# A change to a kernel

A Trainium2 kernel in Tile for eight cores. Each change is traced through the code before it is run; then its result is given, and at the end why.

## The inputs

From the reference program:

~~~python
D_MODEL = 1024
BATCH = 1
SEQ = 512
DEPTH = 4
N_MIXERS = 4
EPS = 1e-6
D_FF = 2816
FFN_CONV = 3
D_RNN = 1280
LRU_BLOCKS = 10
LRU_BLK = D_RNN // LRU_BLOCKS
LRU_CONV = 4
LRU_C = 8.0
D_INNER = 2 * D_MODEL
SSD_HEAD_DIM = 64
SSD_HEADS = D_INNER // SSD_HEAD_DIM
SSD_GROUPS = 4
SSD_HPG = SSD_HEADS // SSD_GROUPS
SSD_STATE = 128
SSD_CONV = 4
SSD_CHUNK = 128
SSD_GN = SSD_GROUPS * SSD_STATE
SSD_CONV_DIM = D_INNER + 2 * SSD_GN
SSD_IN = D_INNER + SSD_CONV_DIM + SSD_HEADS
SWA_HEAD_DIM = 64
SWA_Q_HEADS = D_MODEL // SWA_HEAD_DIM
SWA_KV_HEADS = 4
SWA_GQA = SWA_Q_HEADS // SWA_KV_HEADS
SWA_IN = (SWA_Q_HEADS + 2 * SWA_KV_HEADS) * SWA_HEAD_DIM
WINDOW = 128
SWA_BLOCK = 128
ROPE_THETA = 500000.0
ROT_DIM = SWA_HEAD_DIM // 4
HGRN_EXPAND = 128
HGRN_HEADS = D_MODEL // HGRN_EXPAND
HGRN_DK = HGRN_EXPAND
HGRN_DV = D_MODEL // HGRN_HEADS
HGRN_FD = HGRN_HEADS * HGRN_DK
HGRN_IN = 2 * HGRN_FD + 2 * D_MODEL
HGRN_CHUNK = 64
N_LRU = (DEPTH + 3) // 4
~~~

The reference program's inputs, by name, type and shape, before any split over the cores:

~~~text
x: bfloat16 [1, 512, 1024]
mix_norm: bfloat16 [4, 1024]
ffn_norm: bfloat16 [4, 1024]
ffn_w_up: bfloat16 [4, 1024, 5632]
ffn_conv_w: bfloat16 [4, 3, 5632]
ffn_conv_b: bfloat16 [4, 5632]
ffn_w_down: bfloat16 [4, 2816, 1024]
lru_w_in: bfloat16 [1, 1024, 2560]
lru_conv_w: bfloat16 [1, 4, 1280]
lru_conv_b: bfloat16 [1, 1280]
lru_w_gate: bfloat16 [1, 10, 128, 256]
lru_b_gate: bfloat16 [1, 10, 256]
lru_lambda: bfloat16 [1, 1280]
lru_w_out: bfloat16 [1, 1280, 1024]
ssd_w_in: bfloat16 [1, 1024, 5152]
ssd_conv_w: bfloat16 [1, 4, 3072]
ssd_conv_b: bfloat16 [1, 3072]
ssd_dt_bias: bfloat16 [1, 32]
ssd_a_log: bfloat16 [1, 32]
ssd_d: bfloat16 [1, 32]
ssd_norm: bfloat16 [1, 2048]
ssd_w_out: bfloat16 [1, 2048, 1024]
swa_w_in: bfloat16 [1, 1024, 1536]
swa_q_norm: bfloat16 [1, 64]
swa_k_norm: bfloat16 [1, 64]
swa_sinks: bfloat16 [1, 16]
swa_w_out: bfloat16 [1, 1024, 1024]
hgrn_w_in: bfloat16 [1, 1024, 4096]
hgrn_norm: bfloat16 [1, 128]
hgrn_w_out: bfloat16 [1, 1024, 1024]
hgrn_lower_bounds: bfloat16 [4, 1024]
~~~

## The kernel

This version passes the check below. Parts that the changes do not touch are left out, as marked.

~~~python
# ... lines 1 to 4 stand in the diff
ALL = ("core_a", "core_b", "hbm")
F32 = mybir.dt.float32
BF = mybir.dt.bfloat16
H16 = mybir.dt.float16
ACT = mybir.ActivationFunctionType
ALU = mybir.AluOpType
AX = mybir.AxisListType
# ... lines 12 to 18 stand in the diff
        "ssd_w_out": (None, ALL, None),
        "swa_w_out": (None, ALL, None),
        "hgrn_w_out": (None, ALL, None),
# ... lines 22 to 76 stand in the diff
    with es:
        def pool(name, bufs, **kw):
            return es.enter_context(tc.tile_pool(name=name, bufs=bufs, **kw))
# ... lines 80 to 86 stand in the diff
        psC = pool("psC", 2, space=bass.MemoryType.PSUM)
# ... lines 88 to 92 left out
        x = ins["x"]
# ... lines 94 to 101 stand in the diff
            out=xin[:], in_=x[0].rearrange("(h t) f -> t h f", h=NS)[bass.ds(pid * 32, 32), :, :]
        )
        PN = const.tile([64, 128], BF, name="PN")
# ... lines 105 to 116 left out
        def wtile(name, shape, tag=None, bufs=1):
            return wpool.tile(shape, BF, name=name, tag=tag or name, bufs=bufs)
# ... lines 119 to 134 left out
        for i, nm in ((0, "ffn_conv_w"), (12, "ffn_conv_b")):
# ... lines 136 to 156 left out
        for i, nm in enumerate(("ssd_dt_bias", "ssd_a_log", "ssd_d")):
# ... lines 158 to 164 left out
        selt = nc.inline_tensor(
            np.ascontiguousarray(
                (np.arange(8)[:, None] // 2 == np.arange(8)[None, :] // 2).astype(np.float32) / 512.0
            ),
# ... lines 169 to 176 stand in the diff
            wu = kview(ins["ffn_w_up"][l])
# ... lines 178 to 194 left out
        def ssd_a():
            W["ssdc"] = t = wtile("w_ssdc", [128, 8, 512], "w_in", 2)
            return [
                (t[:, :, 0:256], sw[:, :, bass.ds(pid * 256 + 2048, 256)]),
                (t[:, :, 256:384], sw[:, :, bass.ds(g2 * 128 + 4096, 128)]),
# ... lines 200 to 206 stand in the diff
                (t[:, :, 256:260], sw[:, :, bass.ds(pid * 4 + 5120, 4)]),
# ... lines 208 to 214 stand in the diff
            ]
        def swa_b():
            W["swao"] = o = wtile("w_swao", [128, 1, 1024], "w_o", 2)
# ... lines 218 to 231 left out
        def load(s, part, after, sl=None):
# ... lines 233 to 238 left out
            for dst, src in todo:
                d = nc.sync.dma_start(out=dst, in_=src)
                if after is not None:
                    tc.add_manual_dep(
                        d.ins, after.ins.name,
# ... lines 244 to 261 stand in the diff
        nc.gpsimd.memset(ones256[:], 1.0)
        for h in range(NS):
            ps = psC.tile([128, 256], F32, name="psx", tag="c")
# ... lines 265 to 277 left out
        def diags(name, cols, eng):
# ... lines 279 to 287 stand in the diff
        Aneg = const.tile([128, 4], F32, name="Aneg")
        bro = const.tile([128, 160], F32, name="bro")
        qkw = const.tile([128, 3, 64], F32, name="qkw")
        C = {}
        def setup_ffn():
            nc.vector.memset(prmF[:], 0.0)
            tp = psC.tile([128, 6, 16], BF, name="tpF", tag="c")
            for b in range(2):
                for m in range(3):
                    n = 128 if m < 2 else 96
                    c = 352 * b + 128 * m
                    nc.tensor.transpose(tp[:n, 3 * b + m, :], PF[:, c : c + n], identb[0:16, 0:16])
            for b in range(2):
                nc.vector.tensor_copy(out=prmF[:, 3 * b : 3 * b + 2, :], in_=tp[:, 3 * b : 3 * b + 2, :])
# ... lines 302 to 308 stand in the diff
            nc.scalar.activation(Aneg[:], bro[:, 4:8], ACT.Exp)
            nc.vector.tensor_scalar(Aneg[:], Aneg[:], -1.0, None, ALU.mult)
            hb = const.tile([128, 8], F32, name="hb")
# ... lines 312 to 318 left out
            nc.vector.tensor_scalar(hc[:, 1:2], hc[:, 0:1], -0.5, 0.5, ALU.mult, ALU.add)
            nc.vector.tensor_tensor(out=hc[:, 2:3], in0=hc[:, 0:1], in1=hc[:, 1:2], op=ALU.add)
            for j in range(2):
# ... lines 322 to 328 stand in the diff
        rcv = [const.tile([128, 8, 256], H16, name=f"rcv{i}") for i in range(NR)]
        ssq_all = [const.tile([128, 8, 2], F32, name=f"ssqall{h}") for h in range(2)]
        fin = [HT[0][:, :, 256 * h : 256 * h + 256].bitcast(BF) for h in range(2)]
        shared = [t[:] for t in HT + rcv + ssq_all]
        cc = es.enter_context(
            tc.collective(replica_groups=[list(range(8))], shared_outs=shared, sems=2 * 8 * NS + 4 * NS)
        )
        nsem = [0]
# ... lines 337 to 343 stand in the diff
            if first:
                sqx = work.tile([128, 256], F32, name="sqx", tag="acc1")
                nc.vector.tensor_tensor(out=sqx[:], in0=xres[h][:], in1=xres[h][:], op=ALU.mult)
# ... lines 347 to 353 stand in the diff
            nc.vector.tensor_scalar(ms[:], st[:], EPS, None, ALU.add)
            rs = small.tile([128, 1], F32, name="rs")
# ... lines 356 to 362 stand in the diff
# ... lines 363 to 374 left out
            if gate is not None:
                gate(last)
# ... lines 377 to 388 stand in the diff
                for n in range(2):
                    ps = psB.tile([128, 512], F32, name="pso", tag="b")
                    for i, (l, r) in enumerate(kt):
                        nc.tensor.matmul(
                            ps[:], lhsT=l[:, t::2], rhs=r[:, 512 * n : 512 * n + 512],
                            start=i == 0, stop=i == len(kt) - 1,
                        )
                    o = part[:, 2 * n : 2 * n + 2, t, :]
                    i_ = ps[:].rearrange("p (a b) -> p a b", a=2)
                    if n == 0:
# ... lines 399 to 407 stand in the diff
                rearrange="R (S a) (j f) -> S (j a) R f", sizes=dict(j=8),
            )
            cc.wait_inc(s, inc, acquire=[r[:]])
            return r
        def reduce_in(r, h):
            ps = psC.tile([128, 256], F32, name="psr", tag="c")
# ... lines 414 to 416 left out
        def proj(ps, w, c0, m, src, h):
            for b in range(8):
                nc.tensor.matmul(
                    ps, lhsT=w[:, b, c0 : c0 + m], rhs=src[:, b, 256 * h : 256 * h + 256], start=b == 0, stop=b == 7
                )
        def proj_tok(ps, w, c0, n, src, tok):
            for b in range(8):
                nc.tensor.matmul(
                    ps, lhsT=src[:, b, tok : tok + 128], rhs=w[:, b, c0 : c0 + n], start=b == 0, stop=b == 7
                )
        def conv(ps, dg, nt, ab, h, bias=None, m=128):
            o = HALO + 256 * h - (nt - 1)
            for j in range(nt):
                nc.tensor.matmul(
                    ps, lhsT=dg[:m, j, :m], rhs=ab[:m, o + j : o + j + 256], start=j == 0, stop=j == nt - 1 and bias is None
                )
            if bias is not None:
                nc.tensor.matmul(ps, lhsT=bias, rhs=ones256[:], start=False, stop=True)
        def abh(i, h, m=128):
            return AB[i][:m, :, HALO + 256 * h : HALO + 256 * h + 256]
        def ffn_diags(l):
            return diags("dgF", [prmF[:, 3 * b + m, 3 * l + j : 3 * l + j + 1] for m in range(3) for b in range(2) for j in range(3)], nc.gpsimd)
        def ffn(l, h, src, dg):
            y = work.tile([128, 3, 256], H16, name="ffy")
            def up(m):
                n = 128 if m < 2 else 96
                ps = psA.tile([128, 2, 256], F32, name="psu", tag="a")
# ... lines 444 to 457 stand in the diff
                    out=y[:n, m, :], in0=pv[:n, 0, :], scalar=prmF[:n, m, 12 + l : 13 + l], in1=t[:n],
# ... lines 459 to 475 stand in the diff
            y = work.tile([128, 2, 256], H16, name="lruy")
            px = psA.tile([128, 2, 256], F32, name="psu", tag="a")
# ... lines 478 to 494 stand in the diff
                for j in range(2):
# ... lines 496 to 498 left out
                    nc.tensor.matmul(pg[:, j, :], lhsT=dg[:, 7 * s + 5 + j, :], rhs=ones256[:], start=False, stop=True)
# ... lines 500 to 506 stand in the diff
                nc.scalar.activation(a[:, s, :], tr[s][:, 0, :], ACT.Exp, bias=lk[:, s : s + 1], scale=lk[:, s : s + 1])
# ... lines 508 to 528 left out
            for s in range(2):
                nc.vector.tensor_tensor_scan(
                    out=hs[:, s, :], data0=a[:, s, :], data1=w[:, s, :],
                    initial=(0.0 if h == 0 else lru_state[:, s : s + 1]), op0=ALU.mult, op1=ALU.add,
                )
# ... lines 534 to 541 stand in the diff
        def ssd_diags():
            p = C["prmS"]
# ... lines 544 to 546 left out
# ... lines 547 to 553 stand in the diff
                    proj(ps[:, i, :], w_ssdc, 256 * q + 128 * i, 128, src, h)
# ... lines 555 to 558 left out
            def cv(q):
                pv = psA.tile([128, 2, 256], F32, name="psv", tag="a")
                for i in range(2):
                    u = 5 * (2 * q + i)
# ... lines 563 to 576 stand in the diff
                pz = psA.tile([128, 512], F32, name="psu", tag="a")
                proj_tok(pz[:, 0:260], w_ssdz, 0, 260, src, 256 * h + 128 * c)
# ... lines 579 to 583 left out
            def chunk(c, zt, dr):
# ... lines 585 to 591 left out
                dtA = small.tile([128, 4], H16, name="dtA")
                nc.vector.tensor_tensor(out=dtA[:], in0=dt[:], in1=Aneg[:], op=ALU.mult)
                dtAb = work.tile([128, 4, 128], H16, name="dtAb", tag="w1")
                nc.vector.tensor_copy(out=dtAb[:], in_=dtA[:].unsqueeze(2).to_broadcast([128, 4, 128]))
                tp = psC.tile([128, 3, 128], H16, name="tps", tag="c")
                for i in range(3):
                    nc.tensor.transpose(tp[:, i, :], xs[:, i, ch], ident[:])
                Xt = work.tile([128, 3, 128], H16, name="Xt", tag="h1")
# ... lines 600 to 617 stand in the diff
                nc.scalar.activation(e3[:], pc3[:], ACT.Exp)
# ... lines 619 to 624 left out
                nc.vector.tensor_tensor(
                    out=G[:], in0=LT[:], in1=cb[:].unsqueeze(1).to_broadcast([128, 4, 128]), op=ALU.mult
# ... lines 627 to 633 stand in the diff
                nc.vector.tensor_copy(out=Sb[:], in_=Sst[:])
                yy = psA.tile([128, 2, 4, 64], F32, name="yy", tag="a")
# ... lines 636 to 648 left out
                junk = work.tile([128, 256], BF, name="junk")
                nc.scalar.activation(junk[:], gy[:, c, :], ACT.Square, accum_out=ssq[:, c : c + 1])
# ... lines 651 to 663 stand in the diff
                in1=selrow[:].unsqueeze(1).to_broadcast([128, 2, 8]), op=ALU.mult,
            )
            rs = small.tile([128, 2], F32, name="rs2")
# ... lines 667 to 674 stand in the diff
                tp = psC.tile([128, 2, 128], H16, name="tps", tag="c")
                for i in range(2):
                    nc.tensor.transpose(tp[:, i, :], yn[:, 128 * i : 128 * i + 128], ident[:])
                for i in range(2):
# ... lines 679 to 685 stand in the diff
# ... lines 686 to 688 left out
        def swa(h, src, dg):
            w_swa, w_swao, swamask, swamask0 = W["swa"], W["swao"], C["swamask"], C["swamask0"]
            y = work.tile([128, 256], H16, name="sway", tag="yb")
            def chunk(c):
# ... lines 693 to 699 stand in the diff
                ms = small.tile([128, 3], F32, name="ms3")
                nc.vector.tensor_reduce(out=ms[:], in_=sq[:], axis=AX.X, op=ALU.add)
# ... lines 702 to 704 left out
                nc.vector.tensor_tensor(out=qn[:], in0=qk, in1=ms[:].unsqueeze(2).to_broadcast([128, 3, 64]), op=ALU.mult)
                nc.vector.tensor_tensor(out=qn[:], in0=qn[:], in1=qkw[:], op=ALU.mult)
# ... lines 707 to 724 stand in the diff
                qT = work.tile([64, 2, 128], H16, name="qT")
                nc.scalar.copy(out=qT[:], in_=tp[:, 0:2, :])
# ... lines 727 to 735 stand in the diff
                        sc[:, j, :], lhsT=qT[:, j, :], rhs=KT[:, 128 * b : 128 * b + 256], start=False, stop=j == 1
# ... lines 737 to 750 left out
                nc.vector.tensor_tensor(out=den[:], in0=den[:], in1=esk[:], op=ALU.add)
                nc.vector.reciprocal(out=den[:], in_=den[:])
# ... lines 753 to 766 stand in the diff
                        nc.tensor.matmul(
                            po[64 * j : 64 * j + 64, :], lhsT=VV[:, b + i, :], rhs=pT[:, 2 * j + i, :],
                            start=i == 0, stop=i == 1,
# ... lines 770 to 775 stand in the diff
        Hst = const.tile([128, 128], F32, name="Hst")
        nc.gpsimd.memset(Hst[:], 0.0)
# ... lines 778 to 803 stand in the diff
            nc.vector.tensor_tensor_scan(
                out=cum[:], data0=tb("scanone"), data1=f[:], initial=0.0, op0=ALU.mult, op1=ALU.add
            )
            cum4 = cum[:].rearrange("p (c s) -> p c s", s=64)
# ... lines 808 to 815 stand in the diff
            nc.vector.tensor_tensor(
# ... lines 817 to 824 stand in the diff
                out=d3[:], in0=cum[:].rearrange("p (i s) -> p i s", s=16),
# ... lines 826 to 836 stand in the diff
# ... lines 837 to 842 left out
# ... lines 843 to 849 stand in the diff
                for i in range(4):
                    nc.tensor.matmul(
# ... lines 852 to 867 stand in the diff
                Sb = work.tile([128, 128], H16, name="hSb", tag="Sb")
                nc.vector.tensor_copy(out=Sb[:], in_=Hst[:])
                nc.tensor.matmul(po[r, c // 2, :], lhsT=qe[:, 64 * c : 64 * c + 64], rhs=Sb[:], start=True, stop=False)
                nc.tensor.matmul(po[r, c // 2, :], lhsT=am[r, c // 2, :], rhs=v[r, c // 2, :], start=False, stop=True)
                ds = psC.tile([128, 128], F32, name="hds", tag="c")
                nc.tensor.matmul(ds[:], lhsT=kt[r, c // 2, :], rhs=v[r, c // 2, :], start=True, stop=True)
# ... lines 874 to 882 stand in the diff
                nc.scalar.activation(junk[:, 0:128], o[:, c, :], ACT.Square, accum_out=ss[:, c : c + 1])
# ... lines 884 to 891 stand in the diff
                    out=yn[:, c, :], in0=o[:, c, :], scalar=ss[:, c : c + 1], in1=sg[:, c, :], op0=ALU.mult, op1=ALU.mult
                )
                nc.tensor.transpose(tp[:, c, :], yn[:, c, :], ident[:])
# ... lines 895 to 900 stand in the diff
            pass
# ... lines 902 to 917 left out
# ... lines 918 to 927 stand in the diff
                dgs[1] = ffn_diags(0)
            elif n == 1:
                setup_late()
# ... lines 931 to 943 stand in the diff
                cc.wait_inc(s, inc, acquire=[fin[h]])
                return
# ... lines 946 to 976 stand in the diff
# ... lines 977 to 983 left out
~~~

## The check

Each version is built for the chip and then run in the instruction-level simulator with its race detector on. The run must end, and the outputs must be finite and agree with the reference within bounds. A version can fail by a data race, a semaphore race, a deadlock, NaN or inf, wrong values, a read of memory that it has not written, or a refusal by the build. The simulator fills memory that was never written with NaN and refuses most reads of bytes that still belong to an earlier tile. Tile gives a tile its slot at its first write; tiles of one tag take their slots in the order in which the code first writes them, while other ready work may be reordered; a deadlock over slots is found when the kernel is built.

## Change 1, to the kernel above

~~~diff
--- before.py
+++ after.py
@@ -1,4 +1,5 @@
 import math
+import ml_dtypes
 import numpy as np
 import concourse.bass as bass
 from concourse import mybir
@@ -12,7 +13,8 @@
 EPS = 1e-6
 HALO = 4
 MANUAL = {mybir.EngineType.PE}
-FIN = [(1, 2, 3), (1, 3, 4), (1, 2, 4), (1, 3, 4), (1, 2, 3), (1, 3, 4), (1, 2, 3), (1, 3, 4)]
+A2A, AG = 3.2, 2.9
+LAG = 2
 def input_shard_spec():
     return {
         "ffn_w_down": (None, ALL, None),
@@ -22,55 +24,44 @@
     }
 def _tables():
     p = np.arange(128)
-    blocks = {}
-    blocks["ident"] = np.eye(128)
-    blocks["gsum"] = (p[:, None] % 32 == p[None, :] % 32) / 1024.0
+    fp32, first, late = {}, {}, {}
+    fp32["gsum"] = (p[:, None] % 32 == p[None, :] % 32) / 1024.0
+    first["ident"] = np.eye(128)
     sel = np.zeros((128, 224))
     sel[p[:32], 96 + 16 * (p[:32] % 2) + p[:32] // 2] = 1
-    blocks["sel"] = sel
-    off, cols, n = {}, [], 0
-    for kk, v in blocks.items():
-        off[kk] = (n, v.shape[1])
-        n += v.shape[1]
-        cols.append(v.astype(np.float32))
-    first = np.ascontiguousarray(np.concatenate(cols, 1))
-    first_off, blocks = off, {}
+    first["sel"] = sel
     up = (p[:, None] <= p[None, :]).astype(np.float64)
-    blocks["U"] = up
-    blocks["negU"] = -up
-    blocks["Lst"] = (p[:, None] > p[None, :]).astype(np.float64)
-    blocks["ones"] = np.ones((128, 128))
-    neg = np.where(p[:, None] <= p[None, :], 0.0, -1e30)
-    blocks["ssdmask"] = neg
+    late["U"] = up
+    late["negU"] = -up
+    late["Lst"] = (p[:, None] > p[None, :]).astype(np.float64)
+    late["ones"] = np.ones((128, 128))
+    late["ssdmask"] = np.where(p[:, None] <= p[None, :], 0.0, -1e30)
     prev = np.where(p[None, :] > p[:, None], 0.0, -1e30)
     own = np.where(p[None, :] <= p[:, None], 0.0, -1e30)
-    blocks["swamask"] = np.concatenate([prev, own], 1)
-    blocks["swamask0"] = np.concatenate([np.full((128, 128), -1e30), own], 1)
+    late["swamask"] = np.concatenate([prev, own], 1)
+    late["swamask0"] = np.concatenate([np.full((128, 128), -1e30), own], 1)
     s64 = np.arange(64)
     m64 = (s64[:, None] <= s64[None, :]).astype(np.float64)
-    blocks["hmask"] = np.concatenate([m64, m64], 0)
-    blocks["scanone"] = np.tile((np.arange(256) % 64 != 0).astype(np.float64)[None, :], (128, 1))
+    fl = {}
+    fl["hmask"] = np.concatenate([m64, m64], 0)
+    fl["scanone"] = np.tile((np.arange(256) % 64 != 0).astype(np.float64)[None, :], (128, 1))
     inv = 500000.0 ** (-np.arange(0, 16, 2, dtype=np.float32) / 16)
     ang = np.arange(512, dtype=np.float32)[:, None] * inv[None].astype(np.float32)
     cos = np.cos(ang).reshape(4, 128, 8).transpose(1, 0, 2)
     sin = np.sin(ang).reshape(4, 128, 8).transpose(1, 0, 2)
-    blocks["cos"] = np.concatenate([cos, cos], 2).reshape(128, 64)
-    blocks["sin"] = np.concatenate([-sin, sin], 2).reshape(128, 64)
-    off, cols, n = {}, [], 0
-    for k, v in blocks.items():
-        off[k] = (n, v.shape[1])
-        n += v.shape[1]
-        cols.append(v.astype(np.float32))
-    return first, first_off, np.ascontiguousarray(np.concatenate(cols, 1)), off
-class K:
-    pass
+    fl["cos"] = np.concatenate([cos, cos], 2).reshape(128, 64)
+    fl["sin"] = np.concatenate([-sin, sin], 2).reshape(128, 64)
+    packed = []
+    for blocks, dt in ((fp32, np.float32), (first, ml_dtypes.bfloat16), (late, ml_dtypes.bfloat16), (fl, np.float32)):
+        off, n = {}, 0
+        for name, v in blocks.items():
+            off[name] = (n, v.shape[1])
+            n += v.shape[1]
+        packed.append((np.ascontiguousarray(np.concatenate(list(blocks.values()), 1).astype(np.float32).astype(dt)), off))
+    return packed
 def kernel(tc, ins, outs):
     nc = tc.nc
-    k = K()
-    first_np, foff, tab_np, toff = _tables()
-    first_d = nc.inline_tensor(first_np, name="ftab")
-    tab_d = nc.inline_tensor(tab_np, name="ctab")
-    NT = tab_np.shape[1]
+    tables = [(nc.inline_tensor(a, name=f"tab{i}_np"), a.shape[1], off) for i, (a, off) in enumerate(_tables())]
     NS = 2
     import contextlib
     es = contextlib.ExitStack()
@@ -80,7 +71,6 @@
         const = pool("const", 1)
         wpool = pool("w", 1)
         work = pool("work", 2)
-        work1 = pool("work1", 1)
         small = pool("small", 3)
         psA = pool("psA", 4, space=bass.MemoryType.PSUM)
         psB = pool("psB", 2, space=bass.MemoryType.PSUM)
@@ -94,8 +84,9 @@
         warm = const.tile([128, 1], F32, name="warm")
         nc.vector.memset(warm[:], 1.0)
         nc.scalar.activation(warm[:], warm[:], ACT.Ln)
-        ftab = const.tile([128, first_np.shape[1]], F32, name="ftab")
-        nc.scalar.dma_start(out=ftab[:], in_=first_d[:, :])
+        tabs = [const.tile([128, n], F32 if i in (0, 3) else BF, name=f"tab{i}") for i, (_, n, _) in enumerate(tables)]
+        for i in (1, 0):
+            nc.scalar.dma_start(out=tabs[i][:], in_=tables[i][0][:, :])
         xres = [const.tile([128, 256], F32, name=f"xres{h}") for h in range(NS)]
         xin = const.tile([32, NS, 1024], BF, name="xin")
         nc.sync.dma_start(
@@ -169,8 +160,8 @@
             name="seltab",
         )
         nc.sync.dma_start(out=selrow[:], in_=selt[bass.ds(pid, 1), :].rearrange("o c -> (o c)").partition_broadcast(128))
-        tab = const.tile([128, NT], F32, name="tab")
-        nc.sync.dma_start(out=tab[:], in_=tab_d[:, :])
+        for i in (2, 3):
+            nc.sync.dma_start(out=tabs[i][:], in_=tables[i][0][:, :])
         w_up, w_dn = [None] * 4, [None] * 4
         W = {}
         def ffn_groups(l):
@@ -200,7 +191,7 @@
                 (t[:, :, 384:512], sw[:, :, bass.ds(g2 * 128 + 4608, 128)]),
             ]
         def ssd_b():
-            W["ssdz"] = t = wtile("w_ssdz", [128, 8, 260])
+            W["ssdz"] = t = wtile("w_ssdz", [128, 8, 260], "w_z")
             W["ssdo"] = o = wtile("w_ssdo", [128, 2, 1024], "w_o", 2)
             return [
                 (t[:, :, 0:256], sw[:, :, bass.ds(pid * 256, 256)]),
@@ -208,7 +199,7 @@
                 (o[:], ins["ssd_w_out"][0].rearrange("(b p) c -> p b c", p=128)),
             ]
         def swa_a():
-            W["swa"] = t = wtile("w_swa", [128, 8, 256])
+            W["swa"] = t = wtile("w_swa", [128, 8, 256], "w_z")
             return [
                 (t[:, :, 0:128], aw[:, :, bass.ds(pid * 128, 128)]),
                 (t[:, :, 128:192], aw[:, :, bass.ds(g2 * 64 + 1024, 64)]),
@@ -244,18 +235,12 @@
                         mybir.DependencyInfo(mybir.DependencyClass.Sync, mybir.DependencyReason.DATA), reason="pace",
                     )
         def tb(nm):
-            if nm in foff:
-                o, n = foff[nm]
-                return ftab[:, o : o + n]
-            o, n = toff[nm]
-            return tab[:, o : o + n]
-        def bfc(nm, dt=BF):
-            t = const.tile([128, tb(nm).shape[1]], dt, name=f"c_{nm}_{dt.value}")
-            nc.vector.tensor_copy(out=t[:], in_=tb(nm))
-            return t
-        identb = bfc("ident")
-        sel = bfc("sel")
-        ident = bfc("ident", H16)
+            for t, (_, _, off) in zip(tabs, tables):
+                if nm in off:
+                    return t[:, off[nm][0] : off[nm][0] + off[nm][1]]
+        identb, sel = tb("ident"), tb("sel")
+        ident = const.tile([128, 128], H16, name="ident")
+        nc.vector.tensor_copy(out=ident[:], in_=identb)
         mhalf = const.tile([128, 4], F32, name="mhalf")
         nc.vector.memset(mhalf[:], -0.5)
         ones256 = const.tile([128, 256], BF, name="ones256")
@@ -279,9 +264,9 @@
             t = work.tile([128, len(cols), 128], BF, name=name, tag="dg", bufs=2)
             for i, c in enumerate(cols):
                 if eng is nc.vector:
-                    nc.vector.tensor_scalar(t[:, i, :], identb[:], c, None, ALU.mult)
+                    nc.vector.tensor_scalar(t[:, i, :], identb, c, None, ALU.mult)
                 else:
-                    nc.gpsimd.tensor_tensor(out=t[:, i, :], in0=identb[:], in1=c.to_broadcast([128, 128]), op=ALU.mult)
+                    nc.gpsimd.tensor_tensor(out=t[:, i, :], in0=identb, in1=c.to_broadcast([128, 128]), op=ALU.mult)
             return t
         prmF = const.tile([128, 6, 16], F32, name="prmF")
         hc = const.tile([128, 8], F32, name="hc")
@@ -302,7 +287,7 @@
                 nc.vector.tensor_copy(out=prmF[0:96, 3 * b + 2, :], in_=tp[0:96, 3 * b + 2, :])
         def setup_late():
             for nm in ("U", "negU", "Lst", "ones", "ssdmask", "swamask", "swamask0"):
-                C[nm] = bfc(nm)
+                C[nm] = tb(nm)
             C["prmS"] = prmS = rows_to_cols(PS, 27, "prmS")
             nc.vector.tensor_copy(out=bro[:, 0:14], in_=brow[:, 0:14])
             nc.vector.tensor_copy(out=bro[:, 16:144], in_=brow[:, 16:144])
@@ -322,7 +307,7 @@
                 nc.vector.tensor_scalar(qkw[:, j, :], bro[:, 16:80], 0.125, None, ALU.mult)
             nc.vector.tensor_copy(out=qkw[:, 2, :], in_=bro[:, 80:144])
         HT = [const.tile([128, 8, 512], H16, name=f"HT{i}") for i in range(2)]
-        AB = [const.tile([128, 2, HALO + 512], H16, name=f"AB{i}") for i in range(3)]
+        AB = [const.tile([128, 2, HALO + 512], H16, name=f"AB{i}") for i in range(6)]
         for t in AB:
             nc.gpsimd.memset(t[:, :, 0:HALO], 0.0)
         NR = 2
@@ -337,7 +322,6 @@
         def sem():
             nsem[0] += 1
             return cc.sems[nsem[0] - 1]
-        nx = [0]
         def norm_send(gcol, h, dst, gate=None, first=False):
             junk = work.tile([128, 256], BF, name="junk")
             ss = small.tile([128, 1], F32, name="ss")
@@ -347,7 +331,7 @@
                 nc.vector.tensor_reduce(out=ss[:], in_=sqx[:], axis=AX.X, op=ALU.add)
             else:
                 nc.scalar.activation(junk[:], xres[h][:], ACT.Square, accum_out=ss[:])
-            yield
+            yield 1.05, 1.3
             st = psC.tile([128, 1], F32, name="st", tag="c")
             nc.tensor.matmul(st[:], lhsT=tb("gsum"), rhs=ss[:], start=True, stop=True)
             ms = small.tile([128, 1], F32, name="ms")
@@ -356,7 +340,7 @@
             nc.gpsimd.tensor_tensor(out=rs[:], in0=ms[:], in1=mhalf[:, 0:1], op=ALU.pow)
             hb_ = work.tile([128, 256], H16, name="hbn")
             nc.vector.tensor_scalar(hb_[:], xres[h][:], rs[:], None, ALU.mult)
-            yield
+            yield 0.1, 1.5
             tp = psC.tile([128, 2, 128], H16, name="tpn", tag="c")
             for c in range(2):
                 nc.tensor.transpose(tp[:, c, :], hb_[:, 128 * c : 128 * c + 128], ident[:])
@@ -377,12 +361,14 @@
         def rr(gens):
             gens = list(gens)
             while gens:
+                pe, lat = 0.0, 0.0
                 for g in list(gens):
                     try:
-                        next(g)
+                        p_, l_ = next(g)
+                        pe, lat = pe + p_, max(lat, l_)
                     except StopIteration:
                         gens.remove(g)
-                yield
+                yield pe, lat
         def out_proj(kt, h):
             part = work.tile([128, 4, 2, 256], H16, name="part")
             for t in range(2):
@@ -399,9 +385,8 @@
                         nc.scalar.copy(out=o, in_=i_)
                     else:
                         nc.vector.tensor_copy(out=o, in_=i_)
-                yield
-            r = rcv[nx[0] % NR]
-            nx[0] += 1
+                yield 0.3 * len(kt), 0.1
+            r = rcv[h]
             s = sem()
             inc = cc.remote_dma_broadcast_einops(
                 r[:], part[:].rearrange("p q t f -> p (q t f)"), remote_sem=s,
@@ -444,14 +429,14 @@
                 for b in range(2):
                     proj(ps[:n, b, :], w_up[l], 352 * b + 128 * m, n, src, h)
                 if m == 1:
-                    nc.vector.tensor_copy(out=abh(m, h, n), in_=ps[:n])
+                    nc.vector.tensor_copy(out=abh(3 + m, h, n), in_=ps[:n])
                 else:
-                    nc.scalar.copy(out=abh(m, h, n), in_=ps[:n])
+                    nc.scalar.copy(out=abh(3 + m, h, n), in_=ps[:n])
             def act(m):
                 n = 128 if m < 2 else 96
                 pv = psA.tile([128, 2, 256], F32, name="psv", tag="a")
                 for b in (1, 0):
-                    conv(pv[:n, b, :], dg[:, 6 * m + 3 * b : 6 * m + 3 * b + 3, :], 3, AB[m][:, b, :], h, m=n)
+                    conv(pv[:n, b, :], dg[:, 6 * m + 3 * b : 6 * m + 3 * b + 3, :], 3, AB[3 + m][:, b, :], h, m=n)
                 t = work.tile([128, 256], H16, name="th")
                 nc.scalar.activation(t[:n], pv[:n, 1, :], ACT.Silu, bias=prmF[:n, 3 + m, 12 + l : 13 + l])
                 nc.vector.scalar_tensor_tensor(
@@ -459,17 +444,17 @@
                     op0=ALU.add, op1=ALU.mult,
                 )
             up(0)
-            yield
+            yield 2.0, 0.0
             up(1)
-            yield
+            yield 2.0, 0.0
             act(0)
-            yield
+            yield 0.8, 0.0
             up(2)
-            yield
+            yield 2.0, 0.0
             act(1)
-            yield
+            yield 0.8, 0.0
             act(2)
-            yield
+            yield 0.8, 1.2
             return [(y[: (128 if m < 2 else 96), m, :], w_dn[l][: (128 if m < 2 else 96), m, :]) for m in range(3)]
         lru_state = const.tile([128, 2], F32, name="lst")
         def lru(h, src, dg):
@@ -478,17 +463,17 @@
             for s in range(2):
                 proj(px[:, s, :], w_lru, 128 * s, 128, src, h)
             nc.vector.tensor_copy(out=abh(0, h), in_=px[:])
-            yield
+            yield 2.0, 0.0
             pgt = psA.tile([128, 2, 256], F32, name="psu", tag="a")
             for s in range(2):
                 proj(pgt[:, s, :], w_lru, 256 + 128 * s, 128, src, h)
-            yield
+            yield 2.0, 0.0
             pv = psA.tile([128, 2, 256], F32, name="psv", tag="a")
             for s in range(2):
                 conv(pv[:, s, :], dg[:, 7 * s : 7 * s + 4, :], 4, AB[0][:, s, :], h, bias=dg[:, 7 * s + 4, :])
             xc = work.tile([128, 2, 256], H16, name="xc", tag="h1")
             nc.scalar.copy(out=xc[:], in_=pv[:])
-            yield
+            yield 1.2, 0.8
             tr = []
             for s in range(2):
                 pg = psA.tile([128, 2, 256], F32, name="psv", tag="a")
@@ -500,7 +485,6 @@
                 t = work.tile([128, 2, 256], F32, name=f"tr{s}", tag="tr")
                 nc.scalar.activation(t[:], pg[:], ACT.Tanh, scale=0.5)
                 tr.append(t)
-            yield
             a = work.tile([128, 2, 256], F32, name="la_", tag="w1")
             m = work.tile([128, 2, 256], F32, name="lm_", tag="w2")
             for s in range(2):
@@ -534,8 +518,7 @@
             if h == 0:
                 nc.vector.tensor_copy(out=lru_state[:], in_=hs[:, :, 255])
             nc.vector.tensor_tensor(out=y[:], in0=hs[:], in1=xg[:], op=ALU.mult)
-            yield
-            yield
+            yield 1.0, 7.0
             return [(y[:, s, :], w_lruo[:, s, :]) for s in range(2)]
         Sst = const.tile([128, 256], F32, name="Sst")
         nc.gpsimd.memset(Sst[:], 0.0)
@@ -547,7 +530,7 @@
         def ssd(h, src, dg):
             w_ssdc, w_ssdz, w_ssdo = W["ssdc"], W["ssdz"], W["ssdo"]
             U, negU, Lst, ones, ssdmask = C["U"], C["negU"], C["Lst"], C["ones"], C["ssdmask"]
-            xs = work1.tile([128, 4, 256], H16, name="ssdx")
+            xs = work.tile([128, 4, 256], H16, name="ssdx", tag="A")
             def up(q):
                 ps = psA.tile([128, 2, 256], F32, name="psu", tag="a")
                 for i in range(2):
@@ -563,14 +546,14 @@
                     conv(pv[:, i, :], dg[:, u : u + 4, :], 4, AB[q][:, i, :], h, bias=dg[:, u + 4, :])
                 nc.scalar.activation(xs[:, 2 * q : 2 * q + 2, :], pv[:], ACT.Silu)
             up(0)
-            yield
+            yield 2.0, 0.0
             up(1)
-            yield
+            yield 2.0, 0.0
             cv(0)
             cv(1)
-            yield
+            yield 2.6, 0.0
             ssq = work.tile([128, 2], F32, name="ssq")
-            gy = work1.tile([128, 2, 256], F32, name="gy")
+            gy = work.tile([128, 2, 256], F32, name="gy", tag="B")
             def hb4(ap):
                 return ap.unsqueeze(2).to_broadcast([128, 4, 64])
             def gates(c):
@@ -600,18 +583,18 @@
                 nc.vector.tensor_copy(out=Xt[:], in_=tp[:])
                 cb = psC.tile([128, 128], F32, name="cb", tag="c")
                 nc.tensor.matmul(cb[:], lhsT=xs[:, 2, ch], rhs=xs[:, 3, ch], start=True, stop=True)
-                yield
+                yield 0.3, 2.0
                 sg = psA.tile([128, 4, 128], F32, name="psu", tag="a")
                 nc.tensor.matmul(
-                    sg[:], lhsT=identb[:], rhs=ssdmask[:].unsqueeze(1).to_broadcast([128, 4, 128]), start=True, stop=False
-                )
-                nc.tensor.matmul(sg[:], lhsT=negU[:], rhs=dtAb[:], start=False, stop=False)
+                    sg[:], lhsT=identb, rhs=ssdmask.unsqueeze(1).to_broadcast([128, 4, 128]), start=True, stop=False
+                )
+                nc.tensor.matmul(sg[:], lhsT=negU, rhs=dtAb[:], start=False, stop=False)
                 for j in range(4):
-                    nc.tensor.matmul(sg[:, j, :], lhsT=dtAb[:, j, :], rhs=U[:], start=False, stop=j == 3)
+                    nc.tensor.matmul(sg[:, j, :], lhsT=dtAb[:, j, :], rhs=U, start=False, stop=j == 3)
                 pc3 = psB.tile([128, 3, 4], F32, name="pc3", tag="b")
-                nc.tensor.matmul(pc3[:, 0, :], lhsT=U[:], rhs=dtA[:], start=True, stop=True)
-                nc.tensor.matmul(pc3[:, 1, :], lhsT=Lst[:], rhs=dtA[:], start=True, stop=True)
-                nc.tensor.matmul(pc3[:, 2, :], lhsT=ones[:], rhs=dtA[:], start=True, stop=True)
+                nc.tensor.matmul(pc3[:, 0, :], lhsT=U, rhs=dtA[:], start=True, stop=True)
+                nc.tensor.matmul(pc3[:, 1, :], lhsT=Lst, rhs=dtA[:], start=True, stop=True)
+                nc.tensor.matmul(pc3[:, 2, :], lhsT=ones, rhs=dtA[:], start=True, stop=True)
                 LT = work.tile([128, 4, 128], F32, name="LT", tag="tr")
                 nc.scalar.activation(LT[:], sg[:], ACT.Exp)
                 e3 = small.tile([128, 3, 4], F32, name="e3")
@@ -627,7 +610,7 @@
                 )
                 xw = work.tile([128, 4, 64], H16, name="xw", tag="h4")
                 nc.vector.tensor_tensor(out=xw[:], in0=xdt[:], in1=hb4(e3[:, 1, :]), op=ALU.mult)
-                yield
+                yield 0.8, 1.8
                 sn = psB.tile([128, 4, 64], F32, name="sn", tag="b")
                 nc.tensor.matmul(sn[:], lhsT=Xt[:, 2, :], rhs=xw[:], start=True, stop=True)
                 Sb = work.tile([128, 256], H16, name="Sb", tag="Sb")
@@ -651,13 +634,13 @@
             zd = []
             for c in range(2):
                 zd.append(gates(c))
-                yield
+                yield 1.1, 0.0
             yield from rr([chunk(c, *zd[c]) for c in range(2)])
             s = sem()
             o = ssq_all[h]
             inc = cc.remote_dma_broadcast_einops(o[:], ssq[:], remote_sem=s, repeat="R p c -> S p R c")
             cc.wait_inc(s, inc, acquire=[o[:]])
-            yield
+            yield 0.0, 5.0
             pr = small.tile([128, 2, 8], F32, name="pr")
             nc.vector.tensor_tensor(
                 out=pr[:], in0=o[:].rearrange("p r c -> p c r"),
@@ -667,8 +650,8 @@
             nc.vector.tensor_reduce(out=rs[:], in_=pr[:], axis=AX.X, op=ALU.add)
             nc.vector.tensor_scalar(rs[:], rs[:], EPS, None, ALU.add)
             nc.gpsimd.tensor_tensor(out=rs[:], in0=rs[:], in1=mhalf[:, 0:2], op=ALU.pow)
-            y = work1.tile([128, 2, 256], H16, name="ssdy")
-            yield
+            y = work.tile([128, 2, 256], H16, name="ssdy", tag="C")
+            yield 0.0, 2.0
             for c in range(2):
                 yn = work.tile([128, 256], H16, name="yn", tag="h5")
                 nc.vector.tensor_scalar(yn[:], gy[:, c, :], rs[:, c : c + 1], None, ALU.mult)
@@ -679,7 +662,7 @@
                     nc.scalar.activation(
                         y[:, i, 128 * c : 128 * c + 128], tp[:, i, :], ACT.Copy, scale=C["prmS"][:, 20 + i : 21 + i]
                     )
-            yield
+            yield 0.6, 0.8
             return [(y[:, i, :], w_ssdo[:, i, :]) for i in range(2)]
         KT = const.tile([64, 128 * 5], H16, name="KT")
         VV = const.tile([128, 5, 64], H16, name="VV")
@@ -693,7 +676,7 @@
                 b = 2 * h + c
                 pq = psA.tile([128, 512], F32, name="psu", tag="a")
                 proj_tok(pq[:, 0:256], w_swa, 0, 256, src, 128 * b)
-                yield
+                yield 1.1, 2.8
                 qk = pq[:, 0:192].rearrange("p (a d) -> p a d", a=3)
                 sq = work.tile([128, 3, 64], F32, name="sq3", tag="acc0")
                 nc.scalar.activation(sq[:], qk, ACT.Square)
@@ -707,18 +690,17 @@
                 qr = work.tile([128, 3, 64], H16, name="qr")
                 nc.scalar.copy(out=VV[:, b + 1, :], in_=pq[:, 192:256])
                 nc.scalar.copy(out=qr[:, :, 16:64], in_=qn[:, :, 16:64])
-                cs_o, sn_o = toff["cos"][0] + 16 * b, toff["sin"][0] + 16 * b
-                cosb = tab[:, cs_o : cs_o + 16].unsqueeze(1).to_broadcast([128, 3, 16])
+                cosb = tb("cos")[:, 16 * b : 16 * b + 16].unsqueeze(1).to_broadcast([128, 3, 16])
                 r1 = small.tile([128, 3, 16], F32, name="r1")
                 r2 = small.tile([128, 3, 16], F32, name="r2")
                 nc.vector.tensor_tensor(out=r1[:], in0=qn[:, :, 0:16], in1=cosb, op=ALU.mult)
                 for j in range(2):
-                    snb = tab[:, sn_o + 8 * j : sn_o + 8 * j + 8].unsqueeze(1).to_broadcast([128, 3, 8])
+                    snb = tb("sin")[:, 16 * b + 8 * j : 16 * b + 8 * j + 8].unsqueeze(1).to_broadcast([128, 3, 8])
                     nc.vector.tensor_tensor(
                         out=r2[:, :, 8 * j : 8 * j + 8], in0=qn[:, :, 8 - 8 * j : 16 - 8 * j], in1=snb, op=ALU.mult
                     )
                 nc.vector.tensor_tensor(out=qr[:, :, 0:16], in0=r1[:], in1=r2[:], op=ALU.add)
-                yield
+                yield 0.0, 0.0
                 tp = psC.tile([64, 3, 128], H16, name="tps3", tag="c")
                 for i in range(3):
                     nc.tensor.transpose(tp[:, i, :], qr[:, i, :], ident[:])
@@ -727,9 +709,9 @@
                 nc.vector.tensor_copy(out=KT[:, 128 * (b + 1) : 128 * (b + 2)], in_=tp[:, 2, :])
                 sc = psA.tile([128, 2, 256], F32, name="psu", tag="a")
                 mk = swamask0 if b == 0 else swamask
-                yield
+                yield 0.2, 0.8
                 nc.tensor.matmul(
-                    sc[:], lhsT=ident[:], rhs=mk[:].unsqueeze(1).to_broadcast([128, 2, 256]), start=True, stop=False
+                    sc[:], lhsT=ident[:], rhs=mk.unsqueeze(1).to_broadcast([128, 2, 256]), start=True, stop=False
                 )
                 for j in range(2):
                     nc.tensor.matmul(
@@ -753,14 +735,14 @@
                 pb = work.tile([128, 2, 256], H16, name="pb", tag="w1")
                 for j in range(2):
                     nc.vector.tensor_scalar(pb[:, j, :], pe[:, j, :], den[:, j : j + 1], None, ALU.mult)
-                yield
+                yield 0.5, 2.8
                 tq = psC.tile([128, 4, 128], H16, name="tpq", tag="c")
                 for j in range(2):
                     for i in range(2):
                         nc.tensor.transpose(tq[:, 2 * j + i, :], pb[:, j, 128 * i : 128 * i + 128], ident[:])
                 pT = work.tile([128, 4, 128], H16, name="pT", tag="w2")
                 nc.vector.tensor_copy(out=pT[:], in_=tq[:])
-                yield
+                yield 0.3, 0.6
                 po = psC.tile([128, 128], F32, name="po", tag="c")
                 for j in range(2):
                     for i in range(2):
@@ -770,6 +752,7 @@
                         )
                 nc.scalar.copy(out=y[:, 128 * c : 128 * c + 128], in_=po[:])
             yield from rr([chunk(c) for c in range(2)])
+            yield 0.0, 0.8
             return [(y[:], w_swao[:, 0, :])]
         km = const.tile([128, 4, 4, 64], BF, name="hkm")
         nc.gpsimd.memset(km[:], 0.0)
@@ -778,26 +761,26 @@
         CAP = 1e17
         def hgrn(h, src, dg):
             w_hg, w_hgo = W["hg"], W["hgo"]
-            v = work1.tile([128, 2, 128], H16, name="hv")
-            sg = work1.tile([128, 2, 128], H16, name="hsg")
+            qk = work.tile([128, 2, 256], F32, name="hqk", tag="A")
+            q, kk = qk[:, 0, :], qk[:, 1, :]
+            mix = work.tile([128, 4, 256], H16, name="hmix", tag="B")
+            v, sg = (mix[:, i, :].rearrange("p (c d) -> p c d", c=2) for i in range(2))
+            qe, ke = mix[:, 2, :], mix[:, 3, :]
             for c in range(2):
                 pv = psA.tile([128, 512], F32, name="psu", tag="a")
                 proj_tok(pv[:, 0:256], w_hg, 256, 256, src, 256 * h + 128 * c)
                 nc.vector.tensor_copy(out=v[:, c, :], in_=pv[:, 0:128])
                 nc.scalar.activation(sg[:, c, :], pv[:, 128:256], ACT.Silu)
-                yield
+                yield 1.1, 0.0
             pq = psA.tile([128, 2, 256], F32, name="psu", tag="a")
             proj(pq[:, 1, :], w_hg, 128, 128, src, h)
             proj(pq[:, 0, :], w_hg, 0, 128, src, h)
-            yield
             t = work.tile([128, 256], F32, name="hth", tag="th")
             nc.scalar.activation(t[:], pq[:, 1, :], ACT.Tanh, scale=0.5)
-            q = work1.tile([128, 256], F32, name="hq")
-            nc.scalar.activation(q[:], pq[:, 0, :], ACT.Copy, scale=128.0 ** -0.5)
+            nc.scalar.activation(q, pq[:, 0, :], ACT.Copy, scale=128.0 ** -0.5)
             f = work.tile([128, 256], F32, name="hf", tag="acc0")
-            kk = work1.tile([128, 256], F32, name="hk")
             nc.vector.tensor_scalar(f[:], t[:], hc[:, 1:2], hc[:, 2:3], ALU.mult, ALU.add)
-            nc.vector.tensor_scalar(kk[:], f[:], -1.0, 1.0, ALU.mult, ALU.add)
+            nc.vector.tensor_scalar(kk, f[:], -1.0, 1.0, ALU.mult, ALU.add)
             nc.vector.tensor_scalar(f[:], f[:], 2.0**-63, None, ALU.max)
             nc.scalar.activation(f[:], f[:], ACT.Ln)
             cum = work.tile([128, 256], F32, name="hcum", tag="acc1")
@@ -808,8 +791,7 @@
             tot = cum4[:, :, 63]
             e1 = work.tile([128, 256], F32, name="he1", tag="w2")
             nc.scalar.activation(e1[:], cum[:], ACT.Exp)
-            qe = work1.tile([128, 256], H16, name="hqe")
-            nc.vector.tensor_tensor(out=qe[:], in0=e1[:], in1=q[:], op=ALU.mult)
+            nc.vector.tensor_tensor(out=qe, in0=e1[:], in1=q, op=ALU.mult)
             et = small.tile([128, 4], F32, name="het")
             nc.vector.tensor_copy(out=et[:], in_=e1[:].rearrange("p (c s) -> p c s", s=64)[:, :, 63])
             d2 = work.tile([128, 4, 64], F32, name="hd2", tag="w1")
@@ -817,8 +799,7 @@
                 out=d2[:], in0=tot.unsqueeze(2).to_broadcast([128, 4, 64]), in1=cum4, op=ALU.subtract
             )
             nc.scalar.activation(d2[:], d2[:], ACT.Exp)
-            ke = work1.tile([128, 256], H16, name="hke")
-            nc.vector.tensor_tensor(out=ke[:], in0=d2[:].rearrange("p c s -> p (c s)"), in1=kk[:], op=ALU.mult)
+            nc.vector.tensor_tensor(out=ke, in0=d2[:].rearrange("p c s -> p (c s)"), in1=kk, op=ALU.mult)
             mid = cum[:].rearrange("p (i s) -> p i s", s=16)[:, :, 7]
             d3 = work.tile([128, 16, 16], F32, name="hd3", tag="w3")
             nc.vector.tensor_tensor(
@@ -826,11 +807,11 @@
                 in1=mid.unsqueeze(2).to_broadcast([128, 16, 16]), op=ALU.subtract,
             )
             nc.scalar.activation(d3[:], d3[:], ACT.Exp)
-            qm = work1.tile([128, 256], BF, name="hqm")
+            qm = work.tile([128, 256], BF, name="hqm", tag="hqm")
             nc.vector.scalar_tensor_tensor(
-                out=qm[:], in0=d3[:].rearrange("p i s -> p (i s)"), scalar=CAP, in1=q[:], op0=ALU.min, op1=ALU.mult
-            )
-            kk4 = kk[:].rearrange("p (c s) -> p c s", s=64)
+                out=qm[:], in0=d3[:].rearrange("p i s -> p (i s)"), scalar=CAP, in1=q, op0=ALU.min, op1=ALU.mult
+            )
+            kk4 = kk.rearrange("p (c s) -> p c s", s=64)
             mid4 = cum4[:, :, 7::16]
             for i in range(4):
                 n = 16 * (i + 1)
@@ -843,7 +824,7 @@
                 nc.vector.scalar_tensor_tensor(
                     out=km[:, i, :, :n], in0=d[:, :, :n], scalar=CAP, in1=kk4[:, :, :n], op0=ALU.min, op1=ALU.mult
                 )
-            yield
+            yield 2.1, 5.5
             at = psC.tile([128, 2, 64], F32, name="hat", tag="c")
             for c in range(4):
                 r = slice(64 * (c % 2), 64 * (c % 2) + 64)
@@ -852,16 +833,16 @@
                         at[r, c // 2, 16 * i : 16 * i + 16], lhsT=km[:, i, c, :],
                         rhs=qm[:, 64 * c + 16 * i : 64 * c + 16 * i + 16], start=True, stop=True,
                     )
-            am = work1.tile([128, 2, 64], H16, name="ham")
+            am = work.tile([128, 2, 64], H16, name="ham", tag="h4")
             nc.vector.tensor_tensor(
                 out=am[:], in0=at[:], in1=tb("hmask").unsqueeze(1).to_broadcast([128, 2, 64]), op=ALU.mult
             )
             tk = psC.tile([128, 2, 128], H16, name="tps", tag="c")
             for c in range(2):
                 nc.tensor.transpose(tk[:, c, :], ke[:, 128 * c : 128 * c + 128], ident[:])
-            kt = work1.tile([128, 2, 128], H16, name="hkt")
+            kt = work.tile([128, 2, 128], H16, name="hkt", tag="h2")
             nc.vector.tensor_copy(out=kt[:], in_=tk[:])
-            yield
+            yield 1.2, 0.8
             po = psB.tile([128, 2, 128], F32, name="hpo", tag="b")
             for c in range(4):
                 r = slice(64 * (c % 2), 64 * (c % 2) + 64)
@@ -874,9 +855,9 @@
                 nc.vector.scalar_tensor_tensor(
                     out=Hst[:], in0=Hst[:], scalar=et[:, c : c + 1], in1=ds[:], op0=ALU.mult, op1=ALU.add
                 )
-                yield
+                yield 0.3, 0.5
             ss = small.tile([128, 2], F32, name="hss")
-            o = work1.tile([128, 2, 128], F32, name="ho")
+            o = work.tile([128, 2, 128], F32, name="ho", tag="C")
             nc.scalar.copy(out=o[:], in_=po[:])
             junk = work.tile([128, 256], BF, name="junk")
             for c in range(2):
@@ -884,8 +865,8 @@
             nc.vector.tensor_scalar(ss[:], ss[:], 1.0 / 128, EPS, ALU.mult, ALU.add)
             nc.gpsimd.tensor_tensor(out=ss[:], in0=ss[:], in1=mhalf[:, 0:2], op=ALU.pow)
             y = work.tile([128, 256], H16, name="hy", tag="yb")
-            yn = work1.tile([128, 2, 128], H16, name="hyn")
-            yield
+            yn = work.tile([128, 2, 128], H16, name="hyn", tag="h3")
+            yield 0.0, 1.8
             tp = psC.tile([128, 2, 128], H16, name="tps", tag="c")
             for c in range(2):
                 nc.vector.scalar_tensor_tensor(
@@ -895,6 +876,7 @@
                 nc.scalar.activation(
                     y[:, 128 * c : 128 * c + 128], tp[:, c, :], ACT.Copy, scale=C["prmS"][:, 26:27],
                 )
+            yield 0.3, 0.8
             return [(y[:], w_hgo[:, 0, :])]
         mixers = [lru, ssd, swa, hgrn]
         for _ in rr([norm_send(0, h, HT[0], first=True) for h in range(NS)]):
@@ -918,10 +900,6 @@
         nc.vector.tensor_scalar(w_lruo[:, 1, :], w_lruo[:, 1, :], 0.0625, None, ALU.mult)
         load(1, 0, None)
         dgs = {0: dgL}
-        def compute(n, h):
-            l, sub = n // 2, n % 2
-            kt = yield from (mixers[l](h, HT[sub], dgs.get(n)) if sub == 0 else ffn(l, h, HT[sub], dgs[n]))
-            return (yield from out_proj(kt, h))
         def setup(n):
             if n == 0:
                 setup_ffn()
@@ -931,13 +909,21 @@
                 dgs[2] = ssd_diags()
             elif n in (2, 4, 6):
                 dgs[n + 1] = ffn_diags(n // 2)
+        def compute(n, h):
+            l, sub = n // 2, n % 2
+            kt = yield from (mixers[l](h, HT[sub], dgs.get(n)) if sub == 0 else ffn(l, h, HT[sub], dgs[n]))
+            if h == 0:
+                setup(n)
+            r = yield from out_proj(kt, h)
+            yield 0.0, A2A
+            return r
         def finish(n, h, r):
             l, sub = n // 2, n % 2
             a = reduce_in(r, h)
             tgt = (n + 1, 1) if h == 0 else (n + 2, 0)
             load(*tgt, a, 0)
             if n == 7:
-                ob = work.tile([128, 256], BF, name="ob")
+                ob = work.tile([128, 256], BF, name="ob", tag="junk")
                 nc.vector.tensor_copy(out=ob[:], in_=xres[h][:])
                 s = sem()
                 inc = cc.remote_dma_broadcast_einops(fin[h], ob[:], remote_sem=s, repeat="R p f -> S p R f")
@@ -946,31 +932,26 @@
             yield from norm_send(
                 32 + 8 * l if sub == 0 else 8 * (l + 1), h, HT[1 - sub], gate=lambda i: load(*tgt, i, 1)
             )
-        def drain(g):
-            for _ in g:
-                pass
+            yield 0.25, AG
+        def stream(h):
+            for n in range(8):
+                r = yield from compute(n, h)
+                yield from finish(n, h, r)
         with tc.manual_schedule(engines=MANUAL):
-            f = None
-            for n in range(8):
-                at = FIN[n]
-                for h in range(NS):
-                    g = compute(n, h)
-                    k = 0
-                    while True:
-                        try:
-                            next(g)
-                        except StopIteration as e:
-                            r = e.value
-                            break
-                        if f is not None and k in at:
-                            next(f, None)
-                        if k == 0 and h == 1:
-                            setup(n)
-                        k += 1
-                    if f is not None:
-                        drain(f)
-                    f = finish(n, h, r)
-            drain(f)
+            live = {h: stream(h) for h in range(NS)}
+            ready, steps, now = [0.0, 1.5], [0, 0], 0.0
+            while live:
+                h = min(live, key=lambda i: (max(ready[i], now), ready[i]))
+                if h == 1 and 0 in live and steps[1] + LAG > steps[0]:
+                    h = 0
+                try:
+                    pe, lat = next(live[h])
+                except StopIteration:
+                    del live[h]
+                    continue
+                steps[h] += 1
+                now = max(now, ready[h]) + pe
+                ready[h] = now + lat
         out = outs[0]
         for h in range(NS):
             for q in range(4):
~~~

### Trace

1. Hunks in order, no judgement.
- Imports, `FIN` removed; `A2A, AG = 3.2, 2.9` and `LAG = 2` added.
- `_tables` splits one fp32 table into four: `gsum` (fp32), `ident`/`sel` (bf16), `U`…`swamask0` (bf16), `hmask`/`scanone`/`cos`/`sin` (fp32). `tabs[i]` are loaded by DMA; `tb` searches all four.
- `work1` goes; its tiles move to `work` (2 bufs) tags "A", "B", "C", "hqm", "h2", "h3", "h4". `w_ssdz` and `w_swa` share "w_z", one buf.
- `identb`, `sel`, `C[nm]` become slices, so `[:]` goes.
- `AB` grows from 3 to 6; ffn uses `AB[3 + m]`.
- Every `yield` carries (pe, lat); some are dropped. `rr` sums pe and takes the largest lat.
- `rcv[nx[0] % NR]` becomes `rcv[h]`.
- `setup(n)` moves into `compute(n, 0)`, before `out_proj`.
- The driver becomes two `stream(h)` generators picked by a small time model, under `manual_schedule` for PE.

2. Tables. Are the new operands legal and written? `tabs` 1 and 0 are loaded on the scalar queue, 2 and 3 on sync, and each `tb` slice reads those bytes. `gsum` stays fp32 against the fp32 `ss`; the masks are bf16 as `bfc` made them before. `cos` is 64 columns at `16 * b`, b up to 3, ending at 64; `sin` at `16*3 + 8 + 8` also ends at 64. Closed.

3. Shared tags. "A": `ssdx` is 4·256·2 = 2048 B, `hqk` 2·256·4 = 2048 B. "B": `gy` 2048 B, `hmix` 2048 B. "C": `ssdy` 1024 B, `ho` 1024 B. Two bufs serve h=0 and h=1 of a mixer. `w_swa` follows `w_ssdz`, whose last reader is h=1's `gates`. Its load is issued in `finish` as paced by `load`, whose lines are largely left out. Nothing printed faults it.

4. State between halves. Can h=1 read `lru_state`, `Sst`, `KT` or the AB halo before h=0 writes it? `if h == 1 and 0 in live and steps[1] + LAG > steps[0]: h = 0` lets h=1 run step k only after h=0 has run k and k+1. Both streams have the same steps, so the writes come first. `rcv[h]` matches the old alternation, since the old order of `out_proj` was h=0, 1, 0, 1.

5. PSUM slots under the fixed PE order. psC has 2 bufs, tag "c". Which psC tile lives over a yield? In ssd's `chunk`, `cb` is written before `yield 0.3, 2.0` and read after it by `in1=cb[:].unsqueeze(1)` in the product with `LT`. `LT` comes from `sg`, whose matmuls stand after the yield. `rr` runs both chunks before it yields: tps, cb0, tps, cb1. The two `tps` slots are freed by the copy to `Xt`; cb0 and cb1 then hold both psC slots until the next step of the same stream. The question is whether the other stream ever writes a psC tile in that window.

6. The order has to be computed. Step numbers per stream:
- n=0: 0 (2,0), 1 (2,0), 2 (1.2,.8), 3 (1,7), 4–5 out_proj (.6,.1), 6 (0,3.2), 7 (1.05,1.3), 8 (.1,1.5), 9 (.25,2.9).
- n=1: 10 (2,0), 11 (2,0), 12 (.8,0), 13 (2,0), 14 (.8,0), 15 (.8,1.2), 16–17 (.9,.1), 18 (0,3.2), 19–21 as 7–9.
- n=2: 22–23 up (2,0), 24 cv (2.6,0), 25–26 gates (1.1,0), 27 first chunk part (.6,2), 28 second (1.6,1.8), 29 third, where both generators end (0,0), 30 ssq send (0,5), 31 `pr` (0,2), 32 transposes of `yn` into psC (.6,.8).

7. First trips: h0 step 0 (now 2), the lag forces h0 step 1 (4), h1 step 0 (6), h0 step 2 (7.2), h1 step 1 (9.2), h0 step 3 (10.2, ready 17.2), h1 step 2 (11.4), lag forces h0 step 4 (17.8), h1 step 3 (18.8, ready 25.8), h0 steps 5–8 (25.15), h1 4–5 (27.1), h0 9 (27.35, ready 30.25), h1 6 (ready 30.55).
Middle: h0 10 (32.25), h1 7 (33.3), h0 11 (35.3), h1 8 (35.4), h0 12–13 (38.2), h1 9 (38.45, ready 41.35), h0 14–16 (42.15), h1 10 (44.15), h0 17 (45.05), h1 11 (47.05), h0 18 (ready 50.25), h1 12–14 (50.65), h0 19 (51.7), h1 15 (52.5), h0 20 (53.1), h1 16 (54.6), h0 21 (54.85, ready 57.75), h1 17–18 (55.85, ready 59.05).

8. Into ssd: h0 22 (59.75), h1 19 (60.8), h0 23 (62.8), h1 20 (62.9), h0 24 (65.5), h1 21 (65.75, ready 68.65), h0 25, 26, 27 (68.55, ready 70.55). In h0's window h1 runs step 22, `up(0)`, which writes only psA (70.65). h0 step 28 follows (72.25, ready 74.05). h0's own window closes safely.
Then h1 23 (74.25) and h0 29 (now 74.25). Both are ready at exactly `now`, and `min` takes the first key, h0: step 30, ready 79.25. h1 runs 24 (76.85), 25 (77.95), 26 (79.05). At 79.05 h1 is ahead of 79.25 and the lag holds (27 + 2 ≤ 31), so h1 runs step 27: now 79.65, ready now + 2.0.

9. h1's window is now open, with its cb0 and cb1 in both psC slots. h0 has key (79.65, 79.25) and runs step 31: pe 0.0 leaves `now` unchanged and ready[0] = now + 2.0. That is the same sum as ready[1], an exact tie, and `min` over `{0, 1}` returns 0. So h0 step 32 is emitted before h1 step 28. It holds `tp = psC.tile([128, 2, 128], H16, name="tps", tag="c")` and its transposes on PE.

10. The cycle: h0's first transpose needs a psC slot; both belong to h1's cb0 and cb1. Their release waits for the `G` products, which need `LT`, which needs h1's `sg` matmuls. Those stand later on PE, and `MANUAL = {mybir.EngineType.PE}` keeps PE in code order. The Trainium skill also says that matmuls start and complete in program order. Could a left-out line free `cb` early? Lines 619 to 624 are not printed, but `G` still reads the name `cb` beside `LT`, so the printed read keeps the slot. In the old driver `FIN[2] = (1, 2, 4)` ran the other half's pieces before the first chunk part, outside this window.

11. Remaining places. `swa` holds `pq` in psA over one yield, at most two tiles per half, and its copies need no later PE work. `hgrn` consumes `at`, `tk` and `ds` in the step that writes them. `lru` holds `pgt`, one psA slot per half out of four. No further cycle appears there.

12. Weighing: tables, sizes, state order and `rcv` close. The psC cycle follows from fixed numbers computed while the code is traced, so it is met on every build. Its one weak point is the exact tie and the step count, both taken from printed yields. The forecast is a deadlock over psC slots in the ssd layer, found when the kernel is built.

Verdict before the run: it deadlocks (chance of passing: 10 in 100).

### Result

The version deadlocked.

~~~text
concourse.bass_interp.DeadlockException: Deadlock detected!
Tile dgF_2709 (needed by I-2710, InstTensorTensor from kernel.py::269) is waiting for a slot of tag 'dg' of pool 'work' (bufs=2); all of that tag's slots are held by dgF_1351, dgF_1967.
Tile tps_1293 (needed by I-1294, InstMatmult from kernel.py::660) is waiting for a slot of tag 'c' of pool 'psC' (bufs=2); all of that tag's slots are held by cb_1264, cb_1282.
If the tiles on a line above must be live at the same time, raise bufs= for their tag or give some of them another tag.
Core 0, ins I-1295, InstMatmult from kernel.py::660 deadlocked waiting for instruction I-1294, InstMatmult from kernel.py::660 to start in instruction I-1295
Core 0, ins I-1296, InstActivation from kernel.py::662 deadlocked waiting for instruction I-1295, InstMatmult from kernel.py::660 to complete in instruction I-1296
Core 0, ins I-1296, InstActivation from kernel.py::662 deadlocked waiting for instruction I-1294, InstMatmult from kernel.py::660 to complete in instruction I-1296
Core 0, ins I-1297, InstActivation from kernel.py::662 deadlocked waiting for instruction I-1296, InstActivation from kernel.py::662 to start in instruction I-1297
Core 0, ins I-1301, InstMatmult from kernel.py::660 deadlocked waiting for instruction I-1295, InstMatmult from kernel.py::660 to start in instruction I-1301
Core 0, ins I-1303, InstActivation from kernel.py::662 deadlocked waiting for instruction I-1301, InstMa
~~~

## Trying a fix

Steps 9 and 10 found it: `tps_1293` of h0 step 32 waits for `psC` slots held by `cb_1264` and `cb_1282`. The `dgF_2709` line is likely consequent; the message is cut. The `cb` matmul must follow the yield, beside `sg`, whatever order the driver picks.

~~~diff
--- before.py
+++ after.py
@@ -582,7 +582,7 @@
                 Xt = work.tile([128, 3, 128], H16, name="Xt", tag="h1")
                 nc.vector.tensor_copy(out=Xt[:], in_=tp[:])
+                yield 0.3, 2.0
                 cb = psC.tile([128, 128], F32, name="cb", tag="c")
                 nc.tensor.matmul(cb[:], lhsT=xs[:, 2, ch], rhs=xs[:, 3, ch], start=True, stop=True)
-                yield 0.3, 2.0
                 sg = psA.tile([128, 4, 128], F32, name="psu", tag="a")
                 nc.tensor.matmul(
~~~

Each `cb` is now written and read by `G` in one step, so no printed `psC` tile outlives a yield. The yield numbers stay, so the driver's order is the same and `xs` is still live. `dgF_2709` should get its slot once PE moves past ssd. The remaining risk is another shared tag held over a yield, perhaps in left-out lines, or a race that the deadlock hid. `Hst` spans four steps, but the 5.5 latency keeps h1 behind. A pass is likely. Chance of passing: 77 in 100.

The patched version passed the check.

The run confirms that the `psC` cycle is gone and that 'dg' was no second fault; the patched version was not run on a chip. The patch cures the fault. It gives up issuing the `cb` matmul ahead of the yield, and keeps the new driver and its yield numbers. The doubts about left-out lines and about a hidden race did not come true in this check.

## Why change 1 failed

The deciding rule is that a PSUM tile held at a yield is safe only if its release needs no PE work emitted after another stream's first write, on PE, of a tile that needs the slot. It follows from the stated rule that a slot is taken at first write, and from `MANUAL`, which keeps PE in code order.

Earlier, the halves' computes ran one after the other, and `FIN` let in pieces of the previous `finish` only at chosen yields, in this layer before the first chunk part.

On a chip. The build stops while the instructions are being ordered, so no program exists and nothing reaches a chip.

The trace in hindsight. The forecast was right, and by the real cause. Steps 5 to 10 decided it, with the order computed from the printed yields down to the exact ties; the message confirms the holders and the waiting tile. One step is false, without effect on the forecast: step 1 says that `_tables` splits one fp32 table into four, but the old code already returned two fp32 tables, loaded as `ftab` and `tab`.

Step 11 leaves out hgrn's `po`, which holds a slot of tag "b" over several yields; the message does not mention that tag, and h0's copy frees its slot before h0's `pso`. Step 4 names no `Hst`, whose updates span four steps, more than `LAG` alone covers.

Step 3's `load` and the middle of `norm_send` rest on left-out lines. The patched version passed, so the later layers showed no further fault in this check.

To carry over. When a driver that interleaves two streams replaces one that runs them in turn, and PE is kept in code order, list each PSUM tile still held at a yield whose reader needs a later matmul of the same stream, and check whether the other stream can write that tag in the gap.
